# A change to a kernel

A Trainium2 kernel in raw Bass. Each change is traced through the code before it is run; then its result is given, and at the end why.

## The inputs

From the reference program:

~~~python
D_MODEL = 2048
BATCH = 1
SEQ = 256
DEPTH = 2
N_MEM = 256
HEAD_DIM = 128
N_MEM_HEADS = 4
MEM_W = N_MEM_HEADS * HEAD_DIM
MIX_W = D_MODEL - MEM_W
DN_HEADS = MIX_W // HEAD_DIM
DN_CHUNK = 64
CONV_W = 5
GM_GROUPS = MIX_W // HEAD_DIM
GM_CHUNK = 128
FFN_HIDDEN = 4 * D_MODEL
N_MIXERS = 2
N_DN_LAYERS = (DEPTH + 1) // 2
N_GM_LAYERS = DEPTH // 2
DN_IN = 4 * MIX_W + 4 * DN_HEADS + MEM_W
GM_IN = 2 * MIX_W + MEM_W
RMS_EPS = 1e-6
L2_EPS = 1e-6
kernel_name = "bidir_hybrid_deltanet_gmlp_memxattn"
_drawn_inputs = setup_inputs
def setup_inputs(seed: int = 0) -> dict:
    key = jax.random.key(seed)
    ks = jax.random.split(key, 24)
    f32 = jnp.float32
    nrm = lambda k, shape, scale: jax.random.normal(k, shape, f32) * scale
    gain = lambda k, shape: 1.0 + 0.05 * jax.random.normal(k, shape, f32)
    dt = jnp.exp(jax.random.uniform(ks[5], (N_DN_LAYERS, 2, DN_HEADS), f32)
                 * (np.log(0.1) - np.log(0.001)) + np.log(0.001))
    return {
        "x": nrm(ks[0], (BATCH, SEQ, D_MODEL), 1.0),
        "mem": nrm(ks[1], (BATCH, N_MEM, D_MODEL), 1.0),
        "mem_norm_g": gain(ks[2], (D_MODEL,)),
        "tok_norm_g": gain(ks[3], (DEPTH, D_MODEL)),
        "dn_w_in": nrm(ks[4], (N_DN_LAYERS, D_MODEL, DN_IN), D_MODEL ** -0.5),
        "dn_conv_w": nrm(ks[6], (N_DN_LAYERS, CONV_W, 3 * MIX_W), CONV_W ** -0.5),
        "dn_a_log": jnp.log(jax.random.uniform(ks[7], (N_DN_LAYERS, 2, DN_HEADS), f32, 1.0, 16.0)),
        "dn_dt_bias": dt + jnp.log(-jnp.expm1(-dt)),
        "dn_out_norm_g": gain(ks[8], (N_DN_LAYERS, HEAD_DIM)),
        "gm_w_in": nrm(ks[9], (N_GM_LAYERS, D_MODEL, GM_IN), D_MODEL ** -0.5),
        "gm_v_norm_g": gain(ks[10], (N_GM_LAYERS, MIX_W)),
        "gm_w_s": nrm(ks[11], (N_GM_LAYERS, GM_GROUPS, GM_CHUNK, GM_CHUNK), 0.5 * GM_CHUNK ** -0.5),
        "gm_b_s": gain(ks[12], (N_GM_LAYERS, GM_GROUPS, GM_CHUNK)),
        "mem_w_kv": nrm(ks[13], (DEPTH, D_MODEL, 2 * MEM_W), D_MODEL ** -0.5),
        "tok_w_out": nrm(ks[14], (DEPTH, MIX_W + MEM_W, D_MODEL), (MIX_W + MEM_W) ** -0.5),
        "ffn_norm_g": gain(ks[15], (DEPTH, D_MODEL)),
        "ffn_w1": nrm(ks[16], (DEPTH, D_MODEL, FFN_HIDDEN), D_MODEL ** -0.5),
        "ffn_w2": nrm(ks[17], (DEPTH, FFN_HIDDEN, D_MODEL), FFN_HIDDEN ** -0.5),
        "final_norm_g": gain(ks[18], (D_MODEL,)),
    }
def setup_inputs(seed=0):
    import zlib
    import numpy as np
    out = dict(_drawn_inputs(seed))
    spreads = {}
    factors = {'mem_norm_g': 8.0, 'gm_v_norm_g': 21.964, 'gm_b_s': 11.13, 'dn_out_norm_g': 3.748}
    for name, (base, spread) in spreads.items():
        noise = np.random.default_rng([zlib.crc32(name.encode()), seed]).standard_normal(out[name].shape)
        drawn = base * np.exp(spread * noise) if base else spread * noise
        out[name] = __import__('jax').numpy.asarray(drawn.astype(out[name].dtype))
    for name, factor in factors.items():
        out[name] = (out[name] * factor).astype(out[name].dtype)
    return out
~~~

## The kernel

This version passes the check below. Parts that the changes do not touch are left out, as marked.

~~~python
from contextlib import ExitStack
from itertools import chain
import numpy as np
import concourse.bass as bass
from concourse import mybir
F32 = mybir.dt.float32
F32R = mybir.dt.float32r
ACT = mybir.ActivationFunctionType
ALU = mybir.AluOpType
AX = mybir.AxisListType
P = 128
D = 2048
SEQ = 256
HD = 128
NH = 12
MIX = NH * HD
CONV = 5
HID = 8192
NB = 512
KT = D // P
SLABS = 8
# ... lines 22 to 34 stand in the diff
    i = np.arange(P)
    upper = i[:, None] <= i[None, :]
    c = np.zeros((P, C_ALL), np.float32)
    c[:, C_ID:C_ID + P] = np.eye(P)
    c[:, C_UP:C_UP + P] = upper
# ... lines 40 to 48 stand in the diff
        ok = (i[:, None] % HALF) // s == j[None, :] // s
        c[:, C_LEV + n * HALF:C_LEV + (n + 1) * HALF] = ok
    spread, own = i < 2 * NH, (i >= 32) & (i < 32 + 2 * NH)
    c[:, C_STAT], c[:, C_STAT + 1] = -own.astype(np.float32), spread
    c[:, C_MOVE], c[:, C_MOVE + 1] = spread, own
    head = np.where(spread, i, i - 32) % NH
    c[:, C_HEAD:C_HEAD + NH] = (head[:, None] == np.arange(NH)) & (spread | own)[:, None]
    return c
R_KV, R_QM, R_DN = 0, 2, 3
R_OUT = (19, 58)
R_FFN = (27, 62)
R_GM = 51
B_QM, B_DN, B_GM = 2, 3, 53
B_DN1 = B_DN + 3
B_Z2 = B_DN1 + 10
LATE = ("z", "e0", "e1", "q", "k", "v")
B_OUT = (17, 60)
B_FFN = (21, 64)
PART_A = (0, 1, 6, 7, 2, 3)
# ... lines 68 to 75 stand in the diff
DWV = DFT + 4
DST, DO1, DKS, DQS, DWR, DO2 = DWV + 4, DWV + 6, DWV + 8, DWV + 10, DWV + 12, DWV + 14
# ... lines 78 to 84 stand in the diff
A_FN0 = A_MIX0B + 2
A_RS0 = A_FN0 + 8
A_TN1 = A_RS0 + 1
A_WS = A_TN1 + 8
A_SG = A_WS + 3
A_ATT1 = A_SG + 6
A_MIX1 = A_ATT1 + 12
A_FN1 = A_MIX1 + 6
A_RS = (A_RS0, A_FN1 + 8)
# ... lines 94 to 102 left out
def last_shift(n):
    return 2 * (n >= DMA0) + 2 * (n >= DMA2)
def level_aux(l, direction, what):
    return DI + 6 * l + 2 * (l > V_LEVEL) + 2 * (l > Q_LEVEL) + {"Y": 0, "XT": 2, "XY": 4}[what] + direction
def encoder_trunk(nc, x, mem, x_columns, mem_columns, mem_gain_columns, consts, tok_norm_g, dn_w_in, dn_conv_w, dn_a_log, dn_dt_bias,
                  dn_out_norm_g, gm_w_in, gm_v_norm_g, gm_w_s, gm_b_s, mem_w_kv, tok_w_out, ffn_norm_g,
                  ffn_w1, ffn_w2, final_norm_g, out):
    ctx = ExitStack()
    sem_of = {}
    def sem(name):
        if name not in sem_of:
            sem_of[name] = ctx.enter_context(nc.semaphore(name))
        return sem_of[name]
    def sb(stack, name, shape, dt=F32):
        return stack.enter_context(nc.sbuf_tensor(name, shape, dt))
# ... lines 118 to 123 stand in the diff
        over_Y = ExitStack()
        g_up = sb(over_Y, "g_up", [GATE_K, 4, 4, P], F32R)
        over_Y.close()
        Y = sb(dn, "Y", [P, 2, 8, P])
        attnT = sb(dn, "attnT", [P, 2, 2, 4, P])
        state_out = sb(dn, "state_out", [P, 2, 2, NB])
        pairY = sb(dn, "pairY", [P, 2, 4, P])
        gall = sb(dn, "gall", [P, 2 * G_ROWS, NH])
        gs = sb(dn, "gs", [P, 2 * G_ROWS, 4])
# ... lines 133 to 138 left out
        before = ExitStack()
# ... lines 140 to 143 left out
        before.close()
        projections = sb(dn, "projections", [P, 3 * 2 * NB + 16])
        dn.close()
        late = ExitStack()
        xn_late = sb(late, "xn_late", [P, 2, D])
        relu = sb(late, "relu", [P, 2, 2, NB])
        mixers = ExitStack()
# ... lines 151 to 154 left out
        ws = sb(mixers, "ws", [P, NH, P])
        wsT = sb(mixers, "wsT", [P, NH, P])
# ... lines 157 to 193 left out
        aux = [ctx.enter_context(nc.psum_tensor(f"aux{i}", [P, NB], F32)) for i in range(4)]
# ... lines 195 to 200 left out
        qk_pad = r1[:, 0:8 * padded].rearrange("p (x c t) -> p x c t", x=2, c=4)
        qk_conv = r1[:, 8 * padded:8 * padded + 8 * SEQ].rearrange("p (x c t) -> p x c t", x=2, c=4)
        v_pad = projections[:, 4 * NB:4 * NB + 4 * padded].rearrange("p (c t) -> p c t", c=4)
        xpad = [qk_pad[:, 0], qk_pad[:, 1], v_pad]
        conv = [qk_conv[:, 0], qk_conv[:, 1], projections[:, 2 * NB:4 * NB].rearrange("p (c t) -> p c t", c=4)]
        NT = r1[:, 0:2048].rearrange("p (d m h i) -> p d m h i", d=2, m=2, h=4)
        XL = r1[:, 2048:4096].rearrange("p (d m h i) -> p d m h i", d=2, m=2, h=4)
        XoddT = r1[:, 4096:5120].rearrange("p (d c i) -> p d c i", d=2, c=4)
        XT0 = r1[:, 5120:6144].rearrange("p (m h i) -> p m h i", m=2, h=4)
        Xodd = r1[:, 5120:6144].rearrange("p (d x j) -> p d x j", d=2, x=8)
# ... lines 211 to 216 stand in the diff
        v_new = [by_head(tok[:, 0, d]) for d in range(2)]
        kdec = [by_head(tok[:, 1, d]) for d in range(2)]
        v_tok = [by_head(tok[:, 2, m]) for m in range(2)]
        mem_cols = r1[:, 0:4096].rearrange("p (k t) -> p k t", k=KT)
        x_cols = h[:].rearrange("p m (k t) -> p (m k) t", k=KT // 2)
        early_rows = [attnT[:].rearrange("p a b h i -> p (a b h i)"), state_out[:].rearrange("p a b n -> p (a b n)")]
        early = dict(q=r1[:, 4096:5120].rearrange("p (m c) -> p m c", m=2),
                     qT=r1[:, 5120:6144].rearrange("p (h t) -> p h t", h=4),
                     prob=r1[:, 0:2048].rearrange("p (m h t) -> p m h t", m=2, h=4),
                     probT=r1[:, 2048:4096].rearrange("p (m h t) -> p m h t", m=2, h=4))
# ... lines 227 to 235 left out
        ident = cst[:, C_ID:C_ID + P]
        ones = cst[:, C_ONE:C_ONE + P]
# ... lines 238 to 252 left out
        def drained(e, n, rounds=0):
            e.wait_ge(aux_drained[n % 4], rounds + (n // 4 + 2))
# ... lines 255 to 285 left out
        def _(sp):
# ... lines 287 to 333 left out
            for s in range(SLABS):
                load_mem_pair(s)
                load(mem_w_kv[0], 0, 0, 0, s)
                if s == 3:
                    sp.dma_start(cst[:, 0:P], consts[:, 0:P]).then_inc(sem("identity_loaded"), 16)
# ... lines 339 to 351 left out
            sp.dma_start(cst[:, P:], consts[:, P:]).then_inc(sem("consts_loaded"), 16)
# ... lines 353 to 386 left out
            for part in (PART_A, PART_B):
                for n in range(4):
                    for p in part:
                        for k in range(2):
                            slot = (2 * t + k) % SLOTS
                            sp.wait_ge(tile_used, 2 * t + k + 1 - SLOTS)
                            row = (2 * p + k) * P
# ... lines 394 to 400 left out
            sp.dma_start(vgain[:], gm_v_norm_g[0:1].broadcast_to([P, MIX])).then_inc(sem("vgain_loaded"), 16)
# ... lines 402 to 406 left out
            sp.dma_start(final_gain, final_norm_g.rearrange("(a d) -> a d", a=1)
                         .broadcast_to([P, D])).then_inc(sem("final_gain_loaded"), 16)
# ... lines 409 to 416 left out
        def _(pe):
            def slab(B, s, R, parity, kt0, act_hi, act_lo, first, last):
                for k in range(2):
# ... lines 420 to 423 left out
                    for m in range(2):
# ... lines 425 to 430 left out
                        mm = pe.matmul(acc, act_lo[:, kt, tokens], w_hi[:, slot], start=False,
                                       stop=last and k == 1)
                    mm.then_inc(tile_used, 1)
            def up_slab(B, s, R, parity, j, odd=None):
                for k in range(2):
# ... lines 436 to 438 left out
                    for f in range(4):
# ... lines 440 to 447 left out
                        mm = pe.matmul(acc[:, 0:SEQ], w_lo[:, slot, cols], xT_hi[:, kt, :], start=False, stop=kt == KT - 1,
                                       skip_group_check=True)
                    mm.then_inc(tile_used, 1)
            def rstd_rows(layer):
# ... lines 452 to 454 left out
                for m in range(2):
                    mm = pe.matmul(aux[n % 4][:, m * P:(m + 1) * P], ones, rstd_diag[:, m], start=True, stop=True)
                mm.then_inc(aux_filled[n % 4], 1)
            def first_up(layer):
                for s in range(SLABS):
                    drained(pe, ffn_fill[layer][s])
# ... lines 461 to 464 left out
            def transposes(n, pieces, rounds=0):
                may_fill(pe, n, rounds)
                for col, src in pieces:
                    w = src.shape[0]
                    t = pe.transpose(aux[n % 4][0:src.shape[1], col:col + w], src, cst[0:w, C_ID:C_ID + w])
                t.then_inc(aux_filled[n % 4], 1)
# ... lines 471 to 473 left out
            def block_steps(B, R, fill=None):
                for s in range(SLABS):
                    if fill is not None:
                        drained(pe, fill[s])
# ... lines 478 to 518 left out
            def gates():
# ... lines 520 to 522 left out
                for kt in range(KT):
                    mm = pe.matmul(aux[n % 4][0:96, :], wg_both[:, kt], xT[:, kt], start=kt == 0, stop=kt == KT - 1)
                mm.then_inc(aux_filled[n % 4], 1)
                yield
                drained(pe, n)
# ... lines 528 to 536 left out
                for m in range(2):
                    row = 2 * (G_G + m)
# ... lines 539 to 541 left out
                    mm = pe.matmul(b[:, 48 + m * 24:72 + m * 24], ones, gall[:, row:row + 2, :], start=True, stop=True)
                mm.then_inc(aux_filled[n % 4], 1)
# ... lines 544 to 548 left out
            def attention(layer, n0, R):
# ... lines 550 to 555 left out
                for m in range(2):
                    for hp in range(2):
                        n = n0 + 2 + 2 * m + hp
                        drained(pe, n0 + hp)
                        may_fill(pe, n)
                        for k in range(2):
                            mm = pe.matmul(aux[n % 4][:, k * 256:(k + 1) * 256], qT[:, 2 * hp + k, m * P:(m + 1) * P],
                                           memKT[:, layer, 2 * hp + k, :], start=True, stop=True)
                        mm.then_inc(aux_filled[n % 4], 1)
# ... lines 565 to 571 left out
                for hp in range(2):
                    n = n0 + 10 + hp
                    drained(pe, n0 + 6 + 2 * hp)
                    drained(pe, n0 + 7 + 2 * hp)
                    may_fill(pe, n)
                    for k in range(2):
                        for mt in range(2):
                            mm = pe.matmul(aux[n % 4][:, k * 256:(k + 1) * 256],
                                           memV[:, layer, mt, (2 * hp + k) * P:(2 * hp + k + 1) * P],
                                           probT[:, mt, 2 * hp + k, :], start=mt == 0, stop=mt == 1)
                    mm.then_inc(aux_filled[n % 4], 1)
                yield
            def deltanet(g, base, rnd, roomy=False):
                at = lambda n: base + n + (0 if roomy else last_shift(n))
                bank = lambda n: aux[at(n) % 4]
                fill = lambda n: may_fill(pe, at(n), rnd)
                have = lambda n: drained(pe, at(n), rnd)
                done = lambda mm, n: mm.then_inc(aux_filled[at(n) % 4], 1)
# ... lines 590 to 594 left out
                def product(n, lhs, rhs, width, mats, part=slice(0, P)):
                    fill(n)
                    for i in range(mats):
                        mm = pe.matmul(bank(n)[part, i * width:(i + 1) * width], lhs(i), rhs(i), start=True, stop=True)
                    done(mm, n)
                def by_tokens(X, n0):
                    src = kqT[:, X] if X < 2 else conv[X]
                    pe.wait_ge(sem("silu_done"), g * 3 + (ORDER.index(X) + 1))
                    for m in range(2):
                        transposes(at(n0 + m), [(k * P, src[:, k, m * P:(m + 1) * P]) for k in range(4)], rnd)
                for j, X in enumerate(ORDER):
                    for m in range(2):
                        pe.wait_ge(result_drained[m], g * 6 + (R_DN + X + 3))
                    for hp in range(2):
                        pair_transposes(at(DA + 2 * j + hp), proj[:, X], hp, rnd)
                    yield
                yield
                for _ in range(1 * roomy):
                    yield
                by_tokens(1, DD)
# ... lines 615 to 617 left out
                for f in range(4):
                    fill(DF + f)
                    pe.wait_ge(sem("gates_spread"), g * 4 + (f + 1))
                    done(pe.matmul(bank(DF + f)[:], gate_stat[:, 2 * (f % 2) + f // 2], g_up[:, f].rearrange("p h i -> p (h i)"),
                                   start=True, stop=True), DF + f)
                yield
                pe.wait_ge(sem("silu_done"), g * 3 + 2)
                for m in range(2):
                    for hp in range(2):
                        n = DG + 2 * m + hp
                        fill(n)
                        for k in range(2):
                            hh = 2 * hp + k
                            mm = pe.matmul(bank(n)[:, k * 256:(k + 1) * 256], kqT[:, 1, hh, m * P:(m + 1) * P],
                                           kqT[:, 0:2, hh, m * P:(m + 1) * P], start=True, stop=True)
                        done(mm, n)
                yield
                yield
                for _ in range(1 * roomy):
                    yield
# ... lines 638 to 647 stand in the diff
                    even = lambda c, d: XL[:, d, c // 2, 2 * (c % 2):2 * (c % 2) + 2, :].rearrange(
                        "p h (b two s) -> p h b two s", two=2, s=s)[:, :, :, 0, :]
# ... lines 650 to 659 stand in the diff
                    for d in range(2):
                        pe.wait_ge(sem("odd_columns_ready"), g * 2 * len(LEVELS) + (2 * l + d + 1))
                        transposes(at(level_aux(l, d, "XT")),
                                   [(c * P, two_of(Xodd, d, c)) for c in range(4)], rnd)
                    yield
                    for d in range(2):
                        have(level_aux(l, d, "Y"))
                        have(level_aux(l, d, "XT"))
                        product(level_aux(l, d, "XY"), lambda c: XoddT[:, d, c, :], lambda c: pairY[:, d, c, :], P, 4)
                    if l == V_LEVEL:
                        by_tokens(2, DV)
                    if l == Q_LEVEL:
                        by_tokens(0, DQ)
                    yield
                have(level_aux(len(LEVELS) - 1, 0, "XY"))
                for m in range(2):
                    for hp in range(2):
                        transposes(at(DFT + 2 * m + hp),
                                   [(k * P, XL[:, 0, m, 2 * hp + k, :]) for k in range(2)], rnd)
                yield
                have(level_aux(len(LEVELS) - 1, 1, "XY"))
                for m in range(2):
                    have(DV + m)
                for n in range(4):
                    have(DFT + n)
# ... lines 685 to 689 left out
                for d in range(2):
                    have(DWV + 2 * d)
                    have(DWV + 2 * d + 1)
# ... lines 693 to 739 left out
            def projection_part(part, t, R):
                for n in range(4):
                    for j, p in enumerate(part):
                        if p < 6:
                            drained(pe, mix_fill[0][p])
# ... lines 745 to 757 left out
            def ffn(layer, next_steps, next_fill=None):
                for half in range(2):
# ... lines 760 to 766 left out
                    if half == 0:
                        for n in range(4):
                            drained(pe, A_RS[layer] - n)
# ... lines 770 to 773 left out
                    def last_down(early=3):
# ... lines 775 to 778 left out
                        for m in range(2):
                            tokens = slice(m * P, (m + 1) * P)
                            acc = banks[2 * ((R_FFN[layer] + 11) % 2) + m][:]
                            for kt in range(KT - 2 * early, KT):
# ... lines 783 to 787 left out
                                mm = pe.matmul(acc, hid_lo[:, ht, tokens], w_hi[:, slot], start=False, stop=kt == KT - 1)
                                if m == 1:
                                    mm.then_inc(tile_used, 1)
                                elif kt == KT - 1:
                                    mm.then_inc(sem("first_tokens_done"), 1)
# ... lines 793 to 810 left out
            def mixing():
# ... lines 812 to 816 left out
                for q in range(3):
                    drained(pe, A_WS + q)
                for m in range(2):
                    pe.wait_ge(sem("v_normalised"), m + 1)
                    for q in range(3):
                        n = A_SG + 3 * m + q
                        may_fill(pe, n)
                        for k in range(4):
                            i = 4 * q + k
                            mm = pe.matmul(aux[n % 4][:, k * P:(k + 1) * P], wsT[:, i, :], vg[:, m, i * P:(i + 1) * P],
                                           start=True, stop=True)
                        mm.then_inc(aux_filled[n % 4], 1)
# ... lines 829 to 836 left out
            def out_block(n):
                for s in range(SLABS):
                    if s < 6:
                        drained(pe, mix_fill[1][s])
# ... lines 841 to 856 left out
        def _(act):
            def split(B, s):
                for kt in (2 * s, 2 * s + 1):
                    slot = kt % SLOTS
                    act.wait_ge(landed[slot], B * 32 + 16 * (kt // SLOTS + 1))
                    act.activation(w_hi[:, slot], raw[:, slot], ACT.Copy).then_inc(hi_ready, 1)
# ... lines 863 to 870 left out
            def block_steps(B, drain=None):
                for t in range(8 * B, 8 * B + SLABS):
                    split((t + 2) // 8, (t + 2) % 8)
                    if t % 8 == SLABS - 1 and drain is not None:
# ... lines 875 to 884 left out
            def operand_hi(n, p, gain):
                filled(act, n)
                if gain is None:
                    act.activation(xT_hi[:, 2 * p:2 * p + 2, :], pair(n), ACT.Copy).then_inc(sem("xT_hi_ready"), 2)
# ... lines 889 to 924 left out
            def memory_result(b):
                dst = ktok[:, b // 2, 0, :] if b % 2 == 0 else memV[:, b // 2, 0, :]
# ... lines 927 to 933 left out
            def early_steps():
                for step in range(3 * SLABS):
# ... lines 936 to 942 left out
                    if step == SMALL_STEP + 1:
                        n = A_SMALL
                        filled(act, n)
                        act.activation(gains[:, KT:], aux[n % 4][:, 0:N_SMALL - KT], ACT.Copy).then_inc(sem("other_gains"), 1)
# ... lines 947 to 958 left out
                    if step == GATE_SPLIT_STEP:
                        act.wait_ge(sem("gate_weights_loaded"), 16)
                        act.activation(wg_hi[:], wg, ACT.Copy).then_inc(sem("gate_hi"), 1)
# ... lines 962 to 1010 left out
            def deltanet(g, base, rnd, roomy=False):
                at = lambda n: base + n + (0 if roomy else last_shift(n))
                fil = lambda n: filled(act, at(n), rnd)
                bank = lambda n: aux[at(n) % 4]
                halves = lambda n: bank(n)[:].rearrange("p (k t) -> p k t", k=2)
                free = lambda ins, n: freed(ins, at(n))
# ... lines 1017 to 1020 left out
                def attention_part():
                    if not roomy:
                        slab_done(act, 8 * B_Z2 + 7)
                        act.activation(xT_hi[:, 12:16, :], moT[0], ACT.Copy).then_inc(sem("xT_hi_ready"), 4)
                def silu(X):
                    act.wait_ge(sem("conv_tap"), g * 48 + 16 * (ORDER.index(X) + 1))
                    act.activation(kqT[:, X] if X < 2 else conv[X], conv[X], ACT.Silu).then_inc(sem("silu_done"), 1)
                def squares(X, n0):
                    for m in range(2):
# ... lines 1030 to 1036 left out
                        if X == 0:
                            free(e, n)
                        else:
                            free(act.activation(kdec[m], bank(n)[:].rearrange("p (h i) -> p h i", h=4), ACT.Copy), n)
                for j, X in enumerate(ORDER):
                    if X == 2:
                        fil(DA + 5)
                    for n in (2 * j, 2 * j + 1):
                        fil(DA + n)
                        c = 2 * (n % 2)
                        for k in range(2):
                            w = conv_w[:, bass.ds(g * 4 + (CONV // 2 * 36 + X * 12 + c + k), 1)]
                            act.activation(conv[X][:, c + k], halves(DA + n)[:, k], ACT.Copy, scale=w
                                           ).then_inc(sem("centre_tap"), 1)
                        free(act.activation(xpad[X][:, c:c + 2, 2:2 + SEQ], halves(DA + n), ACT.Copy), DA + n)
                    if X == 2 and not roomy:
                        silu(1)
                    yield
                if roomy:
                    silu(1)
                yield
                for _ in range(1 * roomy):
                    yield
                squares(1, DD)
                yield
                mix_pairs(0, 1)
                yield
                silu(0)
                for f in range(4):
# ... lines 1066 to 1074 stand in the diff
                    for d in range(2):
                        act.activation(NTodd[:, d].rearrange("p x (b s) -> p x b s", s=s),
# ... lines 1077 to 1102 stand in the diff
                    for d in range(2):
                        n = level_aux(l, d, "XT")
                        fil(n)
                        free(act.activation(XoddT[:, d].rearrange("p c i -> p (c i)"), bank(n)[:], ACT.Copy), n)
                    if l + 1 < len(LEVELS):
                        odd_rows(LEVELS[l + 1])
                    if l == V_LEVEL:
                        silu(2)
                    yield
                    if l == Q_LEVEL:
                        squares(0, DQ)
                    yield
                for m in range(2):
                    for hp in range(2):
                        n = DFT + 2 * m + hp
                        fil(n)
                        free(act.activation(XT0[:, m, 2 * hp:2 * hp + 2, :],
                                            bank(n)[:, 0:2 * P].rearrange("p (h i) -> p h i", h=2), ACT.Copy), n)
                yield
                yield
                for d in range(2):
                    fil(DST + d)
                    free(act.activation(S[:, d], by_head(bank(DST + d)[:]), ACT.Copy), DST + d)
# ... lines 1126 to 1128 left out
                for d in range(2):
                    drained(act, at(DO2 + d), rnd)
# ... lines 1131 to 1196 left out
            def hidden(layer, half, it, j):
                act.wait_ge(sem("squared"), half * 8 + it * 2 + (16 * layer + j + 1))
                act.activation(hid_hi[:, bass.ds(it * 8 + 4 * j, 4), :], up_T[:, j], ACT.Copy).then_inc(sem("hidden_hi"), 1)
# ... lines 1200 to 1241 left out
            def values(b):
                def drain():
                    dst, i = (vg, b) if b < 3 else (ug, b - 4)
# ... lines 1245 to 1259 left out
            def out_split():
# ... lines 1261 to 1265 left out
                act.activation(xT_hi[:, 12:16, :], moT[1], ACT.Copy).then_inc(sem("xT_hi_ready"), 4)
# ... lines 1267 to 1280 left out
            for m in range(2):
# ... lines 1282 to 1284 left out
                for n in (0, 1):
                    t = xn_late[:, m, n * NB:(n + 1) * NB]
                    act.activation(t, t, ACT.Copy, scale=rstd[:, 0, m:m + 1]).then_inc(sem(f"output_ready{m}{n}"), 1)
# ... lines 1288 to 1290 left out
        def _(dve):
# ... lines 1292 to 1311 left out
            def block_steps(B, drain=None):
                for t in range(8 * B, 8 * B + SLABS):
                    split((t + 2) // 8, (t + 2) % 8)
                    if t % 8 == SLABS - 1 and drain is not None:
# ... lines 1316 to 1322 left out
            def sum_squares(src, junk, m, k=0):
                dve.tensor_tensor_reduce(out=junk, in0=src, in1=src, scale=1.0, scalar=0.0, op0=ALU.mult,
                                         op1=ALU.add, accum_out=stat[:, k, m:m + 1]).then_inc(sem(f"squares_summed{m}"), 1)
# ... lines 1326 to 1345 left out
            def over(v, n):
                return v.unsqueeze(1).broadcast_to([P, n, v.shape[1]])
# ... lines 1348 to 1367 left out
            def memory_result(b):
                dst = ktok[:, b // 2, 1, :] if b % 2 == 0 else memV[:, b // 2, 1, :]
                return lambda: copy_result(b, b % 2, 1, dst, N_MEM)
            def early_steps():
                for step in range(3 * SLABS):
# ... lines 1373 to 1385 left out
                    if step == GATE_SPLIT_STEP:
                        dve.wait_ge(sem("gate_hi"), 1)
                        dve.tensor_tensor(wg_lo[:], wg, wg_hi[:].bitcast(F32), ALU.subtract).then_inc(sem("gate_weights_split"), 1)
# ... lines 1389 to 1391 left out
            def gates():
# ... lines 1393 to 1412 left out
                drained(dve, n)
                dve.wait_ge(sem("gate_rows_loaded"), 32)
                dve.tensor_tensor(gtmp[:, 0], gt[:, :, 0:24], over(rows24[:, 1], 2), ALU.add).then_inc(steps, 1)
# ... lines 1416 to 1423 left out
                dve.tensor_tensor(gtmp[:, 0], gtmp[:, 0], gtmp[:, 4], ALU.add).then_inc(steps, 1)
                dve.wait_ge(steps, 5)
                dve.tensor_tensor(gtmp[:, 0], gtmp[:, 0], over(rows24[:, 0], 2), ALU.mult).then_inc(steps, 1)
# ... lines 1427 to 1429 left out
                dve.tensor_scalar(gtmp[:, 3], gtmp[:, 3], 1.0, None, ALU.add).then_inc(steps, 1)
# ... lines 1431 to 1437 left out
                drained(dve, n)
# ... lines 1439 to 1447 left out
                dve.tensor_copy(gate_parts[:, :, 0:NH], sums).then_inc(parts, 1)
                dve.wait_ge(parts, 2)
                dve.tensor_tensor(gate_parts[:, :, NH:24], sums, gate_parts[:, :, 0:NH].bitcast(F32), ALU.subtract).then_inc(parts, 1)
# ... lines 1451 to 1458 left out
                dve.tensor_scalar(gate_stat[:], rows_of, *scalars(C_STAT), ALU.mult, ALU.add).then_inc(sem("gate_stat"), 1)
# ... lines 1460 to 1462 left out
            def attention(layer, n0):
# ... lines 1464 to 1475 left out
                for j in range(4):
                    drained(dve, n0 + 2 + j)
# ... lines 1478 to 1487 left out
            def deltanet(g, base, rnd, roomy=False):
                at = lambda n: base + n + (0 if roomy else last_shift(n))
                fil = lambda n: filled(dve, at(n), rnd)
                have = lambda n: drained(dve, at(n), rnd)
                bank = lambda n: aux[at(n) % 4]
                heads = lambda n: by_head(bank(n)[:])
                free = lambda ins, n: freed(ins, at(n))
# ... lines 1495 to 1505 left out
                def convolve(X, *steps):
                    for i in steps:
                        tap = (0, 1, 3, 4)[i]
                        if i == 0:
                            for n in range(2):
                                have(DA + 2 * ORDER.index(X) + n)
                        for c in range(4):
                            w = conv_w[:, bass.ds(g * 4 + (tap * 36 + X * 12 + c), 1)]
                            if i > 0:
                                dve.wait_ge(taps, g * 48 + (16 * ORDER.index(X) + 4 * (i - 1) + c + 1))
                            dve.scalar_tensor_tensor(out=conv[X][:, c], in0=xpad[X][:, c, tap:tap + SEQ], scalar=w,
                                                     in1=conv[X][:, c], op0=ALU.mult, op1=ALU.add).then_inc(taps, 1)
                def means():
                    dve.wait_ge(sem("head_squares1"), g * 8 + 8)
                    dve.tensor_scalar(ss[:, 1], ss[:, 1], 1.0, EPS, ALU.mult, ALU.add).then_inc(sem("head_means"), 1)
# ... lines 1521 to 1555 left out
                else:
                    convolve(1, 2, 3)
                yield
                for i in range(3):
                    convolve(0, i)
                    yield
                convolve(0, 3)
# ... lines 1563 to 1565 left out
                for f in range(4):
                    fil(DF + f)
                    c = (C_BIGF, C_BIGB)[f // 2]
                    free(dve.tensor_tensor(NT[:, f // 2, f % 2], heads(DF + f), over(cst[:, c:c + P], 4), ALU.subtract), DF + f)
# ... lines 1570 to 1572 left out
                for m in range(2):
                    for hp in range(2):
                        n = DG + 2 * m + hp
                        fil(n)
                        view = bank(n)[:].rearrange("p (k two i) -> p k two i", k=2, two=2)
                        for d in range(2):
                            dve.tensor_tensor(attnT[:, d, m, 2 * hp:2 * hp + 2, :], view[:, :, 0, :],
                                              NT[:, d, m, 2 * hp:2 * hp + 2, :], ALU.mult).then_inc(sem("attn_ready"), 1)
                        dve.wait_ge(sem("attn_ready"), g * 8 + (2 * (2 * m + hp) + 2))
                        for d in range(2):
                            for k in range(2):
                                hh = 2 * hp + k
                                e = dve.scalar_tensor_tensor(out=NT[:, d, m, hh, :], in0=view[:, k, 1, :],
                                                             scalar=beta(m, d, hh), in1=NT[:, d, m, hh, :],
                                                             op0=ALU.mult, op1=ALU.mult)
# ... lines 1588 to 1612 stand in the diff
                    for d in range(2):
                        n = level_aux(l, d, "Y")
                        fil(n)
                        for side in range(2):
                            part = slice(side * HALF, (side + 1) * HALF)
                            e = dve.tensor_tensor(pairY[part, d, :, part], heads(n)[part, :, part],
                                                  mask[part].unsqueeze(1).broadcast_to([HALF, 4, HALF]), ALU.mult)
# ... lines 1620 to 1630 stand in the diff
                        fil(n)
# ... lines 1632 to 1639 stand in the diff
                        decayed_keys()
                    yield
                yield
                def new_values(d, m, n, heads_of=slice(0, 4)):
                    fil(n)
                    k = heads_of.stop - heads_of.start
                    b = gs[:, 2 * (G_BETA + m) + d, heads_of].unsqueeze(2).broadcast_to([P, k, P])
                    free(dve.tensor_tensor(v_new[d][:, heads_of], heads(n)[:, 0:k], b, ALU.mult), n)
                for d in range(2):
                    for hp in range(2):
                        new_values(d, d, DWV + 2 * d + hp, slice(2 * hp, 2 * hp + 2))
                yield
                for d in range(2):
                    fil(DO1 + d)
                    free(dve.tensor_copy(o[:, d], bank(DO1 + d)[:]), DO1 + d)
                yield
                for n, kind in ((DKS, G_NEG), (DQS, G_EGC)):
                    for d in range(2):
                        m = 1 - d
                        fil(n + d)
                        if n == DQS:
                            have(DO1 + m)
                        dst = v_tok[m] if n == DKS else by_head(o[:, m])
                        for i in range(4):
                            e = dve.scalar_tensor_tensor(out=dst[:, i], in0=heads(n + d)[:, i],
                                                         scalar=gs[:, 2 * (kind + m) + d, i:i + 1],
                                                         in1=dst[:, i], op0=ALU.mult, op1=ALU.add)
                            if i < 3:
                                e.then_inc(sem("head_part"), 1)
                        free(e, n + d)
# ... lines 1670 to 1698 left out
            def heads_stream():
                for t in range(8 * B_DN, 8 * B_DN1):
                    split((t + 2) // 8, (t + 2) % 8)
                    X = t // 8 - B_DN
# ... lines 1703 to 1705 left out
            def late_stream(g):
                for t in range(40):
# ... lines 1708 to 1716 left out
                    if t in (27, 31):
                        r = R_DN + 6 + t // 28
                        dve.wait_ge(tile_used, g * 80 + (16 * B_DN1 + 2 * t + 2))
                        for m in range(2):
                            dst = late_sums[t // 28][:, m]
# ... lines 1722 to 1744 left out
            def relu_result(layer, n, R, j):
                drained(dve, A_RS[layer])
# ... lines 1747 to 1783 left out
            def final_scale(m):
                dve.wait_ge(sem("eps_added"), 1)
                dve.wait_ge(sem("block_squares"), 7 + m)
                dve.tensor_reduce(stat[:, 0, m:m + 1], parts[:, m], AX.X, ALU.add).then_inc(sem("final_sums"), 1)
# ... lines 1788 to 1854 left out
            def gate(b):
                for m in range(2):
                    dve.wait_ge(result_drained[m], R_GM + 4 + b + 3)
                for m in range(2):
                    if b == 0:
                        for q in range(3):
                            drained(dve, A_SG + 3 * m + q)
# ... lines 1862 to 1892 left out
        def _(pool):
            def inverse_root(dst, src, width, mult, eps, name, first):
                pool.tensor_scalar(dst, src, mult, eps, ALU.mult, ALU.add).then_inc(sem(name), 1)
                pool.wait_ge(sem(name), first + 1)
                pool.tensor_tensor(dst, dst, neg_half[:, 0:width], ALU.pow).then_inc(sem(name), 1)
# ... lines 1898 to 1914 left out
            for hp in range(2):
                drained(pool, A_ATT0 + 10 + hp)
            heads = lambda v: v.unsqueeze(2).broadcast_to([P, 4, P])
            over = lambda v: v.unsqueeze(1).broadcast_to([P, 4, P])
# ... lines 1919 to 1924 left out
            def deltanet(g, base, rnd, roomy=False):
                at = lambda n: base + n + (0 if roomy else last_shift(n))
                have = lambda n: drained(pool, at(n), rnd)
# ... lines 1928 to 1933 left out
                for c in (0, 2 + SEQ):
                    pool.tensor_tensor(v_pad[:, :, c:c + 2], z, z, ALU.add).then_inc(sem("v_padded"), 1)
# ... lines 1936 to 1944 left out
            drained(pool, A_GATE + 3)
# ... lines 1946 to 1991 left out
~~~

## The check

Each version is built for the chip and then run in the instruction-level simulator with its race detector on. The run must end, and the outputs must be finite and agree with the reference within bounds. A version can fail by a data race, a semaphore race, a deadlock, NaN or inf, wrong values, a read of memory that it has not written, or a refusal by the build. The simulator fills memory that was never written with NaN and refuses most reads of bytes that still belong to an earlier tile.

## Change 1, to the kernel above

~~~diff
--- before.py
+++ after.py
@@ -22,13 +22,16 @@
 STAGE = 22528
 SLOTS = 8
 EPS = 1e-6
-LEVELS = (2, 4, 8, 16, 32, 64)
+LEVELS = (16, 32, 64)
+BLK = 16
 HALF = P // 2
 BIG = 1e30
-C_ID, C_UP, C_LO, C_BIGF, C_BIGB, C_M1L, C_M1T, C_ONE, C_LEV = (0, 128, 256, 384, 512, 640, 768, 896, 1024)
+C_ID, C_UP, C_LO, C_BIGF, C_BIGB, C_BLOCK, C_ONE, C_LEV = (0, 128, 256, 384, 512, 640, 768, 896)
 C_STAT, C_MOVE, C_HEAD = (C_LEV + len(LEVELS) * HALF + n for n in (0, 2, 4))
-C_ALL = C_HEAD + NH
+C_DIAG, C_SIDE = C_HEAD + NH, C_HEAD + NH + BLK
+C_ALL = C_SIDE + 2
 GATE_K = 56
+BLOCK_STEPS = 5 + 3 * 7 + 1
 G_G, G_GC, G_EGC, G_EKD, G_BETA, G_NEG = 0, 2, 4, 6, 8, 10
 G_ROWS = 12
 def shape_constants():
@@ -40,9 +43,10 @@
     c[:, C_LO:C_LO + P] = upper.T
     c[:, C_BIGF:C_BIGF + P] = np.where(upper, 0.0, BIG)
     c[:, C_BIGB:C_BIGB + P] = np.where(upper.T, 0.0, BIG)
-    first = (i[:, None] % 2 == 1) & (i[None, :] == i[:, None] - 1)
-    c[:, C_M1L:C_M1L + P] = -first.astype(np.float32)
-    c[:, C_M1T:C_M1T + P] = -first.T.astype(np.float32)
+    c[:, C_BLOCK:C_BLOCK + P] = i[:, None] // BLK == i[None, :] // BLK
+    c[:, C_DIAG:C_DIAG + BLK] = i[:, None] % BLK == np.arange(BLK)[None, :]
+    for side in range(2):
+        c[:, C_SIDE + side] = -(i // BLK % 2 == side).astype(np.float32)
     c[:, C_ONE:C_ONE + P] = 1.0
     j = np.arange(HALF)
     for n, s in enumerate(LEVELS):
@@ -68,8 +72,8 @@
 PART_B = (4, 5)
 A_SMALL, A_KT, A_GATE, A_ATT0, A_DN = 0, 1, 5, 9, 21
 ORDER = (1, 0, 2)
-DA, DD, DF, DG, DH, DI = 0, 6, 8, 12, 16, 20
-V_LEVEL, Q_LEVEL = 2, 4
+DA, DD, DF, DG, DH, DB, DI = 0, 6, 8, 12, 16, 18, 25
+V_LEVEL, Q_LEVEL = 0, 1
 DV = DI + 6 * (V_LEVEL + 1)
 DQ = DI + 6 * (Q_LEVEL + 1) + 2
 DFT = DI + 6 * len(LEVELS) + 4
@@ -78,7 +82,7 @@
 DN_AUX = DO2 + 2
 A_KT1 = A_DN + 2 * DN_AUX
 A_DN2 = A_KT1 + 4
-DMA0, DMA2 = DF, DI
+DMA0, DMA2 = DF, DB
 A_MIX0 = A_DN2 + DMA0
 A_MIX0A = A_DN2 + DMA2 + 2
 A_MIX0B = A_DN2 + DN_AUX + 4
@@ -118,6 +122,9 @@
     with ctx:
         cst = sb(ctx, "cst", [P, C_ALL])
         dn = ExitStack()
+        over_r1 = ExitStack()
+        rounded = sb(over_r1, "rounded", [P, 4352], F32R)
+        over_r1.close()
         r1 = sb(dn, "r1", [P, 6192])
         tok = sb(dn, "tok", [P, 3, 2, NB])
         kqT = sb(dn, "kqT", [P, 2, 4, SEQ])
@@ -211,6 +218,13 @@
         Wmat = [XT0, XL[:, 1]]
         S = state_out[:, 0].rearrange("p d (h i) -> p d h i", h=4)
         o = state_out[:, 1]
+        blk_rows = r1[:, 5120:5632].rearrange("p (d x c) -> p d x c", d=2, x=8)
+        blk_turned = r1[:, 5632:5888].rearrange("p (x c) -> p x c", x=8)
+        blk = r1[:, 4352:4608].rearrange("p (x c) -> p x c", x=16)
+        blk_term = r1[:, 4608:4864].rearrange("p (x c) -> p x c", x=16)
+        chooser = rounded[:, 2048:2048 + (BLK - 2) * P].rearrange("p (k i) -> p k i", i=P)
+        blk_hi = rounded[:, 3840:4096]
+        blk_lo = rounded[:, 4096:4352]
         NTodd = Y[:, 0].rearrange("p (d x) i -> p d (x i)", d=2).rearrange("p d (x i) -> p d x i", x=8)
         sq = attnT[:].rearrange("p a b h i -> p (a b) h i")
         by_head = lambda t: t.rearrange("p (h i) -> p h i", h=4)
@@ -638,10 +652,29 @@
                 for m in range(2):
                     have(DG + 2 * m)
                     have(DG + 2 * m + 1)
-                    for d in range(2):
-                        transposes(at(DH + 2 * m + d), [(k * P, NT[:, d, m, k, :]) for k in range(4)], rnd)
+                    transposes(at(DH + m), [(k * P, NT[:, 1, m, k, :]) for k in range(4)], rnd)
                 yield
                 mix_pairs(2, 3)
+                yield
+                def spread_rows(*slots):
+                    for j in slots:
+                        fill(DB + j)
+                        if j == 0:
+                            pe.wait_ge(sem("block_parts"), g * 2 + 2)
+                            pe.wait_ge(sem("rows_chosen"), g + 1)
+                        for i in range(2):
+                            row = BLK - 2 - 2 * j - i
+                            for part in (blk_hi, blk_lo):
+                                mm = pe.matmul(bank(DB + j)[:, i * 256:(i + 1) * 256], chooser[:, row - 1], part,
+                                               start=part is blk_hi, stop=part is blk_lo)
+                        done(mm, DB + j)
+                yield
+                spread_rows(0, 1, 2, 3)
+                yield
+                yield
+                spread_rows(4, 5, 6)
+                yield
+                yield
                 yield
                 two_of = lambda t, d, c: t[:, d, 2 * c:2 * c + 2, :].rearrange("p x j -> p (x j)")
                 for l, s in enumerate(LEVELS):
@@ -650,10 +683,7 @@
                     for d in range(2):
                         pe.wait_ge(sem("odd_rows_ready"), g * 2 * len(LEVELS) + (2 * l + d + 1))
                         if l == 0:
-                            if d == 0:
-                                pe.wait_ge(sem("x0_vector"), g * 2 + 2)
-                            else:
-                                pe.wait_ge(sem("x0_back"), g * 4 + 4)
+                            pe.wait_ge(sem("blocks_placed"), g * 2 + (d + 1))
                         else:
                             have(level_aux(l - 1, d, "XY"))
                         product(level_aux(l, d, "Y"), lambda c: two_of(NTodd, d, c), lambda c: even(c, d), P, 4)
@@ -1066,9 +1096,20 @@
                     drained(act, at(DF + f), rnd)
                     act.activation(NT[:, f // 2, f % 2], NT[:, f // 2, f % 2], ACT.Exp).then_inc(sem("decay_ready"), 1)
                 yield
+                act.wait_ge(sem("silu_done"), g * 3 + 2)
+                act.activation(chooser.rearrange("p k (b i) -> p k b i", i=BLK),
+                               ident.rearrange("p (b k) -> p k b", k=BLK)[:, 1:BLK - 1].unsqueeze(3)
+                               .broadcast_to([P, BLK - 2, P // BLK, BLK]), ACT.Copy).then_inc(sem("rows_chosen"), 1)
                 yield
                 attention_part()
                 yield
+                for m in range(2):
+                    drained(act, at(DG + 2 * m), rnd)
+                    drained(act, at(DG + 2 * m + 1), rnd)
+                for q in range(4):
+                    part = slice(32 * q, 32 * q + 32)
+                    act.activation(blk_rows[part], NT[part, :, :, :, part].rearrange("p d m h i -> p d (m h) i"),
+                                   ACT.Copy).then_inc(sem("block_rows"), 1)
                 for _ in range(1 * roomy):
                     yield
                 def odd_rows(s):
@@ -1077,26 +1118,23 @@
                                        NT[:, d].rearrange("p m h (b two s) -> p (m h) b two s", two=2, s=s)[:, :, :, 1, :],
                                        ACT.Copy).then_inc(sem("odd_rows_ready"), 1)
                 for m in range(2):
-                    n = DH + 2 * m + 1
+                    n = DH + m
                     fil(n)
-                    act.wait_ge(sem("x0_back"), g * 4 + (2 * m + 1))
                     free(act.activation(NT[:, 1, m].rearrange("p h i -> p (h i)"), bank(n)[:], ACT.Copy), n)
                 for m in range(2):
-                    drained(act, at(DG + 2 * m), rnd)
-                    drained(act, at(DG + 2 * m + 1), rnd)
-                    drained(act, at(DH + 2 * m + 1), rnd)
+                    drained(act, at(DH + m), rnd)
                 odd_rows(LEVELS[0])
                 yield
                 mix_pairs(2, 3)
                 yield
+                for _ in range(6):
+                    yield
                 for l, s in enumerate(LEVELS):
                     for d in range(2):
                         if l > 0:
                             drained(act, at(level_aux(l - 1, d, "XY")), rnd)
-                        elif d == 0:
-                            act.wait_ge(sem("x0_vector"), g * 2 + 2)
                         else:
-                            act.wait_ge(sem("x0_back"), g * 4 + 4)
+                            act.wait_ge(sem("blocks_placed"), g * 2 + (d + 1))
                         act.activation(Xodd[:, d].rearrange("p x (b s) -> p x b s", s=s),
                                        XL[:, d].rearrange("p m h (b two s) -> p (m h) b two s", two=2, s=s)[:, :, :, 1, :],
                                        ACT.Copy).then_inc(sem("odd_columns_ready"), 1)
@@ -1588,25 +1626,78 @@
                                 if (d, k) != (1, 1):
                                     e.then_inc(sem("n_part"), 1)
                         free(e, n)
-                    have(DG + 2 * m)
-                    have(DG + 2 * m + 1)
-                    dst = XL[:, 1, m]
-                    dve.tensor_tensor(dst, NT[:, 1, m], over(cst[:, C_M1L:C_M1L + P], 4), ALU.mult).then_inc(sem("x0_back"), 1)
-                    dve.wait_ge(sem("x0_back"), g * 4 + (2 * m + 1))
-                    dve.tensor_tensor(dst, dst, over(ident, 4), ALU.add).then_inc(sem("x0_back"), 1)
                     if m == 1:
                         attention_part()
                     yield
-                for _ in range(1 * roomy):
-                    yield
-                for m in range(2):
-                    n = DH + 2 * m
-                    fil(n)
-                    free(dve.tensor_tensor(XL[:, 0, m], heads(n), over(cst[:, C_M1L:C_M1L + P], 4), ALU.mult), n)
-                    have(n)
-                    dve.tensor_tensor(XL[:, 0, m], XL[:, 0, m], over(ident, 4), ALU.add).then_inc(sem("x0_vector"), 1)
+                if roomy:
+                    dve.wait_ge(sem("v_padded"), g * 2 + 2)
+                    convolve(2, 0)
+                    yield
+                made = sem("block_step")
+                base_made = g * (BLOCK_STEPS)
+                side = lambda i: cst[:, C_SIDE + i:C_SIDE + i + 1]
+                dve.wait_ge(sem("block_rows"), g * 4 + 4)
+                dve.transpose(blk_turned, blk_rows[:, 0]).then_inc(made, 1)
+                halves_of = (blk_turned, blk_rows[:, 1])
+                for i in range(2):
+                    for d in (1, 0):
+                        x = slice(8 * d, 8 * d + 8)
+                        if i == 0:
+                            if d == 0:
+                                dve.wait_ge(made, base_made + 1)
+                            dve.tensor_scalar(blk[:, x], halves_of[d][:, :, 0:BLK], side(0), None, ALU.mult).then_inc(made, 1)
+                        else:
+                            dve.wait_ge(made, base_made + 3 - d)
+                            dve.scalar_tensor_tensor(out=blk[:, x], in0=halves_of[d][:, :, BLK:2 * BLK], scalar=side(1),
+                                                     in1=blk[:, x], op0=ALU.mult, op1=ALU.add).then_inc(made, 1)
+                dve.wait_ge(made, base_made + 5)
+                dve.tensor_copy(blk_hi, blk.rearrange("p x c -> p (x c)")).then_inc(sem("block_parts"), 1)
+                dve.wait_ge(sem("block_parts"), g * 2 + 1)
+                dve.tensor_tensor(blk_lo, blk.rearrange("p x c -> p (x c)"), blk_hi.bitcast(F32), ALU.subtract
+                                  ).then_inc(sem("block_parts"), 1)
                 yield
                 mix_pairs(2, 3)
+                yield
+                def eliminate(*slots):
+                    for j in slots:
+                        fil(DB + j)
+                        for i in range(2):
+                            row = BLK - 2 - 2 * j - i
+                            dve.wait_ge(made, base_made + 5 + 3 * j + 2 * i)
+                            e = dve.tensor_tensor(blk_term[:, :, 0:row], bank(DB + j)[:, i * 256:(i + 1) * 256]
+                                                  .rearrange("p (x c) -> p x c", c=BLK)[:, :, 0:row],
+                                                  blk[:, :, row:row + 1].broadcast_to([P, 16, row]), ALU.mult)
+                            if i == 0:
+                                e.then_inc(made, 1)
+                                dve.wait_ge(made, base_made + 5 + 3 * j + 1)
+                            else:
+                                free(e, DB + j)
+                                have(DB + j)
+                            dve.tensor_tensor(blk[:, :, 0:row], blk[:, :, 0:row], blk_term[:, :, 0:row], ALU.add
+                                              ).then_inc(made, 1)
+                if not roomy:
+                    dve.wait_ge(sem("v_padded"), g * 2 + 2)
+                    convolve(2, 0)
+                convolve(2, 1)
+                yield
+                eliminate(0, 1)
+                yield
+                eliminate(2, 3)
+                yield
+                convolve(2, 2)
+                convolve(2, 3)
+                yield
+                eliminate(4, 5, 6)
+                yield
+                dve.wait_ge(made, base_made + 5 + 21)
+                dve.tensor_tensor(blk, blk, cst[:, C_DIAG:C_DIAG + BLK].unsqueeze(1).broadcast_to([P, 16, BLK]), ALU.add
+                                  ).then_inc(made, 1)
+                dve.wait_ge(made, base_made + BLOCK_STEPS)
+                for d in range(2):
+                    dve.tensor_tensor(XL[:, d].rearrange("p m h (b c) -> p (m h) b c", c=BLK),
+                                      blk[:, 8 * d:8 * d + 8].unsqueeze(2).broadcast_to([P, 8, P // BLK, BLK]),
+                                      cst[:, C_BLOCK:C_BLOCK + P].rearrange("p (b c) -> p b c", c=BLK).unsqueeze(1)
+                                      .broadcast_to([P, 8, P // BLK, BLK]), ALU.mult).then_inc(sem("blocks_placed"), 1)
                 yield
                 for l, s in enumerate(LEVELS):
                     mask = cst[:, C_LEV + l * HALF:C_LEV + (l + 1) * HALF]
@@ -1620,11 +1711,6 @@
                             if side == 0:
                                 e.then_inc(sem("y_half"), 1)
                         free(e, n)
-                    if l == 0:
-                        dve.wait_ge(sem("v_padded"), g * 2 + 2)
-                        convolve(2, 0)
-                    elif l == 1:
-                        convolve(2, 2)
                     yield
                     for d in range(2):
                         n = level_aux(l, d, "XY")
@@ -1632,8 +1718,6 @@
                         t = XL[:, d].rearrange("p m h (b two s) -> p (m h) b two s", two=2, s=s)[:, :, :, 0, :]
                         free(dve.tensor_tensor(t, t, bank(n)[:].rearrange("p (x b s) -> p x b s", x=8, s=s),
                                                ALU.subtract), n)
-                    if l < 2:
-                        convolve(2, 2 * l + 1)
                     if l == V_LEVEL:
                         scaled_values()
                     if l == V_LEVEL + 1:
~~~

### Trace

1. Hunks, in order.
 - Constants: `LEVELS` goes from six to three. `C_M1L`/`C_M1T` give way to `C_BLOCK`, `C_DIAG`, `C_SIDE`.
 - Slots: `DH` shrinks from 4 to 2, `DB` adds 7, and `DI` becomes 25. `V_LEVEL`, `Q_LEVEL` and `DMA2` move.
 - SBUF: `rounded` (F32R, 4352 columns) aliases `r1`. New views are `blk_rows`, `blk_turned`, `blk`, `blk_term`, `chooser`, `blk_hi`, `blk_lo`.
 - PE: two transposes instead of four, `spread_rows` into `DB..DB+6`, and a wait on `blocks_placed`.
 - ACT: writes `chooser` and `blk_rows`; the waits on `x0_*` go.
 - DVE: the X0 code is replaced by transpose, split, `eliminate` and placement; `convolve(2, ...)` moves.

2. Column map of `r1`.
 - `NT` is 0:2048 and `XL` is 2048:4096. `chooser` is 2048:3840 (14*128 = 1792), `blk_hi` 3840:4096, `blk_lo` 4096:4352, `blk` 4352:4608, `blk_term` 4608:4864, `blk_rows` 5120:5632, `blk_turned` 5632:5888.
 - With padding of 260, `qk_conv` is 2080:4128. Can `chooser` overwrite live convolution data? ACT waits `sem("silu_done"), g * 3 + 2`, after k and q have both passed into `kqT`. Closed.

3. Can `XoddT` (4096:5120) overwrite `blk` while DVE still places direction 1? ACT's loop waits `blocks_placed` for d=0 and then for d=1 before the first `XoddT` evacuation. Closed. `Xodd` over `blk_rows` also follows `blocks_placed`.

4. Operands.
 - `chooser[:, row - 1]` has a one at p = 16b+row for each column 16b+i, so the matmul spreads row `row` of each 16-block. Rows run 14 down to 1 and indices 13 down to 0, inside 14 entries.
 - Both operands are F32R, written by ACT Copy and by DVE. The two 256-column groups in a bank are opened one after the other. Closed.
 - The DVE transpose works in 32×32 blocks, as the Trainium skill's VectorE page states. `blk_rows` holds exactly the diagonal 32-blocks. Closed.

5. `block_step` counts: transpose 1, i=0 gives 2 and 3, i=1 gives 4 and 5. Slot j=0 goes 6, 7 (with `free` between) and 8. The wait for j=1, i=0 is 5+3 = 8. After j=6 the count is 26, matching `base_made + 5 + 21`. The diagonal add makes 27 = `BLOCK_STEPS`. Closed.

6. Bank slots within one call: `DV` = 31, `DQ` = 39, and level 1 starts at 25+6+2 = 33. Level 2 starts at 25+12+4 = 41, and `DFT` = 25+18+4 = 47. Every index is used once. Closed within a call.

7. Slots across calls.
 - `DWV` 51, `DST` 55, `DO1` 57, `DKS` 59, `DQS` 61, `DWR` 63, `DO2` 65, so `DN_AUX` = 67. Before it was 20+36+4 = 60 for `DFT` and 80 for `DN_AUX`. 80 is twenty whole turns of four banks; 67 is not a multiple of four.
 - Does that matter? `bank = lambda n: aux[at(n) % 4]` fixes the bank when the code is built. `drained` waits `rounds + (n // 4 + 2)`, with `rnd` passed in. `conv_w[:, bass.ds(g * 4 + (...), 1)]` and waits such as `g * 48 + (...)` are the forms of a loop variable held in a register. `A_KT1 = A_DN + 2 * DN_AUX` reserves two such trips from one base.
 - The loop header and the value of `rnd` are left out, so this reading rests on those forms.

8. Two trips by hand, base 21.
 - Trip 0 uses n = 21..87. Bank 1 (21, 25, ..., 85) gets 17 fills, banks 2 and 3 get 17 each, bank 0 (24..84) gets 16.
 - Trip 1 starts again on bank 1, although the continued numbering would be 88, bank 0. No single whole `rnd` fits 17, 17, 17 and 16.
 - With 67//4 = 16, the second trip's n=21 asks for the count that slot 85 already gave. ACT's `fil(DA + n)` is met before PE has made the new transpose, so ACT's read of bank 1 is not ordered with PE's write. The Trainium skill's PSUM page says such an unordered pair on one bank and quadrant is a collision with wrong data.
 - With 17, bank 0 would instead wait for a fill that never comes.

9. Later counts under `rnd` = 16. n=156 on bank 0 expects fill 40, but six early fills plus 32 make the next one 39, so a consumer there would wait for ever. That lies after the unordered reads of trip 1.

10. Numerics of `eliminate`.
 - The recurrence X[r,:] = L[r,:] + sum X[r,k]L[k,:], with k descending, is right if `blk` is strictly triangular.
 - Is it? `upper = i[:, None] <= i[None, :]` includes the diagonal, and `C_BIGF` is zero there, so the decay on the diagonal is exp(0) = 1. `attnT` needs that.
 - `NT` is then multiplied by `view[:, k, 1, :]` and beta, which leaves beta times k·k on the diagonal. The removed `C_M1L` mask dropped it; `C_SIDE` and `C_BLOCK` do not.

11. Consequence. At `row`, partition p%16 == row uses `blk[:, :, row:row + 1]` = -beta·k·k and rescales its own row. Then adding `C_DIAG` gives 1 - beta·k·k where 1 is needed. No printed line zeroes that diagonal, so a run that reached the end would be wrong.

12. Remaining: `convolve(2, 0)` still follows `v_padded`, and steps 0, 1, 2, 3 stay in order in both modes. `silu(2)` at level 0 follows the taps. `mix_pairs(2, 3)` sits between `DH` and `DB`, matching `DMA2 = DB`. Closed.

13. Two faults stand. The diagonal left in `blk` spoils values on every schedule, but only shows when outputs are compared. The slot count of 67, carried over a two-trip loop with static banks, is met earlier: at the start of the second trip consumers pass on stale fill counts and touch PSUM unordered with PE. The forecast is a data race on the aux banks, with wrong values the next likeliest if the hidden loop code absorbs the remainder.

Verdict before the run: it fails with a data race (chance of passing: 4 in 100).

### Result

The version failed with a data race.

~~~text
RaceCondition: Single-core race (core 0)
WRITE(r1) without proper synchronization with prior op READ(r1) which is Activation instruction #231, but this WRITE is only synchronized with Activation instructions through #228.
Prior Instruction I-14687 : ACT Activation wait:S[aux_drained0]>=11 out=[dt.float32@r1_set+5120:[[6192, 32], [1, 512]]] in=[dt.float32@r1_set:[[6192, 32], [128, 16], [1, 32]], 0, 1, 0] func=ActivationFunctionType.Copy  update:S[block_rows]++1
Current Instruction I-14696 : ACT Activation wait:S[aux_filled1]>=10 out=[dt.float32@r1_set+1024:[[6192, 128], [1, 512]]] in=[dt.float32@aux1_set:[[512, 128], [1, 512]], 0, 1, 0] func=ActivationFunctionType.Copy  update:S[aux_drained1]++1
~~~

## Trying a fix

Activation #231 (`block_rows`) reads `NT` at r1 column 0, partitions 0 to 31, all 16 matrices. The later Activation writes r1+1024, `NT[:, 1, 0]`, from aux1. Its `aux_filled1>=10` orders it after PE, but ACT's own order is known only through #228. The change added the four copies and no wait for them; ACT must wait for `block_rows` at `g * 4 + 4`, just before the overwrites. Two faults behind it are mended too. `DN_AUX` is 67, while `rnd` likely advances whole turns of four banks: one more real slot, `DB + 7`, makes 68. The diagonal beta times k·k enters `blk`, so `row` rescales itself: it must be zeroed before `eliminate`. Plain `C_SIDE` and a factor `C_DIAG - 1` do that without new columns.

~~~diff
--- before.py
+++ after.py
@@ -32,5 +32,7 @@
 C_ALL = C_SIDE + 2
 GATE_K = 56
-BLOCK_STEPS = 5 + 3 * 7 + 1
+BLOCK_STEPS = 6 + 3 * 6 + 2 + 1
+def slot_rows(j):
+    return (BLK - 2 - 2 * j, BLK - 3 - 2 * j) if j < 6 else (8 - j,)
 G_G, G_GC, G_EGC, G_EKD, G_BETA, G_NEG = 0, 2, 4, 6, 8, 10
 G_ROWS = 12
@@ -47,5 +49,5 @@
     c[:, C_DIAG:C_DIAG + BLK] = i[:, None] % BLK == np.arange(BLK)[None, :]
     for side in range(2):
-        c[:, C_SIDE + side] = -(i // BLK % 2 == side).astype(np.float32)
+        c[:, C_SIDE + side] = (i // BLK % 2 == side).astype(np.float32)
     c[:, C_ONE:C_ONE + P] = 1.0
     j = np.arange(HALF)
@@ -73,5 +75,5 @@
 A_SMALL, A_KT, A_GATE, A_ATT0, A_DN = 0, 1, 5, 9, 21
 ORDER = (1, 0, 2)
-DA, DD, DF, DG, DH, DB, DI = 0, 6, 8, 12, 16, 18, 25
+DA, DD, DF, DG, DH, DB, DI = 0, 6, 8, 12, 16, 18, 26
 V_LEVEL, Q_LEVEL = 0, 1
 DV = DI + 6 * (V_LEVEL + 1)
@@ -663,6 +665,5 @@
                             pe.wait_ge(sem("block_parts"), g * 2 + 2)
                             pe.wait_ge(sem("rows_chosen"), g + 1)
-                        for i in range(2):
-                            row = BLK - 2 - 2 * j - i
+                        for i, row in enumerate(slot_rows(j)):
                             for part in (blk_hi, blk_lo):
                                 mm = pe.matmul(bank(DB + j)[:, i * 256:(i + 1) * 256], chooser[:, row - 1], part,
@@ -673,5 +674,5 @@
                 yield
                 yield
-                spread_rows(4, 5, 6)
+                spread_rows(4, 5, 6, 7)
                 yield
                 yield
@@ -1118,4 +1119,5 @@
                                        NT[:, d].rearrange("p m h (b two s) -> p (m h) b two s", two=2, s=s)[:, :, :, 1, :],
                                        ACT.Copy).then_inc(sem("odd_rows_ready"), 1)
+                act.wait_ge(sem("block_rows"), g * 4 + 4)
                 for m in range(2):
                     n = DH + m
@@ -1652,4 +1654,8 @@
                                                      in1=blk[:, x], op0=ALU.mult, op1=ALU.add).then_inc(made, 1)
                 dve.wait_ge(made, base_made + 5)
+                dve.scalar_tensor_tensor(out=blk, in0=cst[:, C_DIAG:C_DIAG + BLK].unsqueeze(1).broadcast_to([P, 16, BLK]),
+                                         scalar=cst[:, C_ONE:C_ONE + 1], in1=blk, op0=ALU.subtract, op1=ALU.mult
+                                         ).then_inc(made, 1)
+                dve.wait_ge(made, base_made + 6)
                 dve.tensor_copy(blk_hi, blk.rearrange("p x c -> p (x c)")).then_inc(sem("block_parts"), 1)
                 dve.wait_ge(sem("block_parts"), g * 2 + 1)
@@ -1662,13 +1668,14 @@
                     for j in slots:
                         fil(DB + j)
-                        for i in range(2):
-                            row = BLK - 2 - 2 * j - i
-                            dve.wait_ge(made, base_made + 5 + 3 * j + 2 * i)
+                        rows = slot_rows(j)
+                        start = 6 + 3 * min(j, 6) + max(j - 6, 0)
+                        for i, row in enumerate(rows):
+                            dve.wait_ge(made, base_made + start + 2 * i)
                             e = dve.tensor_tensor(blk_term[:, :, 0:row], bank(DB + j)[:, i * 256:(i + 1) * 256]
                                                   .rearrange("p (x c) -> p x c", c=BLK)[:, :, 0:row],
                                                   blk[:, :, row:row + 1].broadcast_to([P, 16, row]), ALU.mult)
-                            if i == 0:
+                            if i < len(rows) - 1:
                                 e.then_inc(made, 1)
-                                dve.wait_ge(made, base_made + 5 + 3 * j + 1)
+                                dve.wait_ge(made, base_made + start + 1)
                             else:
                                 free(e, DB + j)
@@ -1688,5 +1695,5 @@
                 convolve(2, 3)
                 yield
-                eliminate(4, 5, 6)
+                eliminate(4, 5, 6, 7)
                 yield
                 dve.wait_ge(made, base_made + 5 + 21)
~~~

The ACT wait covers all four copies before either overwrite. Eight block slots give `DN_AUX` 68, seventeen turns; rows 2 and 1 now have a slot each, and the masking step keeps `block_step` at 27. The diagonal becomes exactly one. Risks are a left-out line that fixes the old number of turns, a level-dependent wait in left-out code upset by the moved `V_LEVEL` and `Q_LEVEL`, and untested aliases in `r1`. A pass is somewhat more likely than not. Chance of passing: 57 in 100.

The patched version passed the check.

The run confirms that the patch passes together; no hunk was tested alone, and the patched version was not run on a chip. The ACT wait cures the race and keeps the block elimination. The try's "no wait for them" holds for ACT alone: DVE does wait for `block_rows` at `g * 4 + 4` before its transpose, but nothing orders ACT's overwrite after that wait. The masking step removes a diagonal that the code does show. The "one more real slot" answers a guess at left-out loop lines: no run showed a fault in 67, and it costs an extra bank fill and drain in each call. No further place to mend shows in the printed code.

## Why change 1 failed

The deciding rule is the message's own: an overwrite must be synchronized with the completion of the earlier read, and in this check program order between two compute instructions on ScalarE does not supply that. `fil(n)` does not help, because PE's transposes wait for the `DG` drains and not for `block_rows`. The earlier kernel had no such copy; its `x0_back` wait covered DVE's reads of `NT`.

Chip harm is unclear. The Trainium skill's TensorE page calls ScalarE's queue strict FIFO, and the stale same-engine accesses measured on the VectorE page are reads after writes, while this pair is a write after a read.

The trace in hindsight. The trace named the right kind of failure by a wrong cause: it put the race on PSUM banks against PE in the second trip, but it is ACT against ACT on `r1`, in a call at base 21. Step 1 noted "the waits on `x0_*` go", but no step asked what then ordered ACT's overwrite of `NT[:, 1, m]` after ACT's own new reads of `NT`.

Step 8, "ACT's read of bank 1 is not ordered with PE's write", step 9's endless wait and step 13's "earlier" fault rest on guessed loop lines, and no run bears them out. The try took up the same guess. The fill counts 17, 17, 17 and 16 recount correctly for one call of 67 slots.

Steps 10 and 11 hold by the code: the diagonal stays in `blk` in the failing version. The patched version zeroes it before `eliminate`. The wrong values themselves were never shown by a run, since the race ended the failing one first.

To carry over. When a change adds reads of a buffer that is later rewritten, check that some semaphore wait or explicit drain orders the rewrite after the new reads' completion. This check asks for that even when ScalarE's own compute instructions do both, as here.
